# A change to a kernel

A Trainium2 kernel in raw Bass. Each change is traced through the code before it is run; then its result is given, and at the end why.

## The inputs

From the reference program:

~~~python
D_MODEL = 1024
BATCH = 1
SEQ = 256
DEPTH = 1
CHUNK = 64
GMLP_BLOCK = 128
GMLP_GROUPS = 4
GMLP_WIDTH = D_MODEL
GMLP_GROUP_DIM = GMLP_WIDTH // GMLP_GROUPS
SB_HEADS = 16
SB_HEAD_DIM = 64
SB_WIDTH = SB_HEADS * SB_HEAD_DIM
SB_QBLOCK = 128
D_FF = 2816
N_BRANCHES = 2
D_IN = 2 * GMLP_WIDTH + 3 * SB_WIDTH + N_BRANCHES * D_MODEL
EPS = 1e-6
DEPTH_2 = 2
N_MIXERS = 4
HEAD_DIM = 128
GLA_HEADS = 4
GLA_DK = D_MODEL // 2 // GLA_HEADS
GLA_DV = D_MODEL // GLA_HEADS
GLA_GATE_RANK = 16
GLA_GATE_NORMALIZER = 16.0
GLA_COLS = (GLA_HEADS * GLA_DK, GLA_HEADS * GLA_DK, GLA_HEADS * GLA_DV, GLA_HEADS * GLA_DV, GLA_GATE_RANK)
MOBA_HEADS = D_MODEL // HEAD_DIM
MOBA_BLOCK = 256
MOBA_TOPK = 3
MOBA_QCHUNK = 16
MOBA_COLS = (D_MODEL, D_MODEL, D_MODEL)
ROPE_THETA = 500000.0
ROPE_DIM = HEAD_DIM // 4
NEG_INF = -1e30
GDN_HEADS = D_MODEL // HEAD_DIM
GDN_DK = HEAD_DIM
GDN_WIDTH = GDN_HEADS * GDN_DK
GDN_CONV = 4
HGRN_HEADS = 8
HGRN_F_DIM = 128
def setup_inputs(seed=0):
    out = dict(first_inputs(seed))
    for name, value in second_inputs(seed + 1).items():
        if name != "x":
            out[name + "_2"] = value
    return out
def setup_inputs(seed=0):
    import zlib
    import numpy as np
    out = dict(_drawn_inputs(seed))
    spreads = {}
    factors = {'b_gate': 5.086,
     'gmlp_ln_g': 4.105,
     'gmlp_ln_b': 3.698,
     'ff2_norm': 2.933,
     'gla_b_gk_2': 8.0,
     'gla_norm_g_2': 8.0}
    for name, (base, spread) in spreads.items():
        noise = np.random.default_rng([zlib.crc32(name.encode()), seed]).standard_normal(out[name].shape)
        drawn = base * np.exp(spread * noise) if base else spread * noise
        out[name] = __import__('jax').numpy.asarray(drawn.astype(out[name].dtype))
    for name, factor in factors.items():
        out[name] = (out[name] * factor).astype(out[name].dtype)
    return out
~~~

## The kernel

This version passes the check below. Parts that the changes do not touch are left out, as marked.

~~~python
from contextlib import ExitStack
import numpy as np
import concourse.bass as bass
from concourse import mybir
F32 = mybir.dt.float32
FR = mybir.dt.float32r
I32 = mybir.dt.int32
ALU = mybir.AluOpType
ACT = mybir.ActivationFunctionType
AX = mybir.AxisListType.X
P = 128
D = 1024
FF = 2816
NR = 5
NS = 6
# ... lines 16 to 25 left out
def turn_pieces():
    rest, parts = 0.15915494309189533577, []
    for shift in (15, 28, 41, 54):
        part = np.floor(rest * 2.0 ** shift + 0.5) / 2.0 ** shift
# ... lines 30 to 36 left out
def build(nc, x, ff1_norm, ff1_w_gate, ff1_w_up, ff1_w_down, mix_norm, w_in, b_gate, gmlp_ln_g, gmlp_ln_b,
# ... lines 38 to 41 left out
    with ctx:
        sems = {}
        def S(name):
            if name not in sems:
                sems[name] = ctx.enter_context(nc.semaphore("s_" + name))
            return sems[name]
# ... lines 48 to 51 left out
        wh = sb("wh", [P, NS, 1024], FR)
        wl = sb("wl", [P, NS, 1024], FR)
        X = sb("X", [P, 2, D])
        XTH = sb("XTH", [P, 8, 256], FR)
        XTL = sb("XTL", [P, 8, 256], FR)
        gbc = sb("gbc", [P, D])
        bbc = sb("bbc", [P, D])
        SC = sb("SC", [P, 4, 512])
        ident = sb("ident", [P, P])
# ... lines 61 to 68 left out
        ps = ctx.enter_context(nc.psum_tensor("ps", [P, 8, 512], F32))
# ... lines 70 to 78 left out
        gcol = st[:, 72:80]
# ... lines 80 to 190 left out
        def wh_of(j):
            return wh[:, place[j], :] if place[j] < NS else wh2[:, place[j] - NS, :]
        def wl_of(j):
            return wl[:, place[j], :] if place[j] < NS else wl2[:, place[j] - NS, :]
# ... lines 195 to 209 left out
        def bank_of(name, t):
            return 2 * (blocks[name][0] % 2) + t
# ... lines 212 to 247 left out
        for half in range(2):
# ... lines 249 to 257 left out
        for half in range(2):
# ... lines 259 to 263 left out
        for key in (("la", 0), ("la", 1), "dec"):
# ... lines 265 to 271 left out
        for half in range(2):
# ... lines 273 to 286 left out
        plan_aux_h("f4")
        def aux_bank(key):
            return aux_table[key][0]
        def filled(key):
            return S("filled"), aux_table[key][1]
        def emptied(key):
            sem, count = aux_table[key][3]
# ... lines 294 to 299 stand in the diff
            return slice(t * P, (t + 1) * P)
        def cols(half):
            return slice(512 * half, 512 * half + 512)
        def hsl(half):
            return slice(4 * half, 4 * half + 4)
        SCALED = (1, 2, 3)
        def load_chunk(e, j):
            src, n, width, k0 = chunks[j]
            if j >= NR:
                e.wait_ge(S("wl"), j - NR + 1)
            e.dma_start(raw[:, j % NR, 0:n * width].rearrange("p (k n) -> p k n", k=n), src).then_inc(
                S(f"raw{j % NR}"), 16)
        def sp_program(e):
            def load_half(j, h):
# ... lines 314 to 322 stand in the diff
            e.dma_start(X[:, 1, :], x[0, P:2 * P, :]).then_inc(S("x1"), 16)
            for j in range(HALVES, len(chunks)):
                load_chunk(e, j)
            for t in range(2):
                for h in range(2):
                    e.wait_ge(S(f"xg{t}{h}"), 7)
                    e.dma_start(out[0, rows(t), cols(h)], X[:, t, cols(h)]).then_inc(S("stored"), 16)
            e.wait_ge(S("stored"), 64)
        pe_seen = {"fills": 0}
        def pe_last_fill(key, ins):
            pe_seen["fills"] += 1
            assert aux_table[key][1] == pe_seen["fills"], key
            ins.then_inc(S("filled"), 1)
        def pe_wait_free(e, key):
            for sem, count in filter(None, aux_table[key][2]):
                e.wait_ge(S(sem), count)
        def pe_turn(e, key, srcs):
            pe_wait_free(e, key)
            for i, src in enumerate(srcs):
                ins = e.transpose(ps[:, aux_bank(key), i * P:(i + 1) * P], src, ident[:, :])
            pe_last_fill(key, ins)
        def pe_turn_x(e, stage, t, half):
            key = ("x", stage, t, half)
            if stage == 1:
                e.wait_ge(S("x1" if t else f"x0{half}"), 16)
            else:
                e.wait_ge(S(f"xg{t}{half}"), stage - 1)
            if stage in SCALED[1:]:
                pe_turn(e, key, [SC[:, 2 * t + half, rows(i)] for i in range(4)])
            else:
                pe_turn(e, key, [X[:, t, half * 512 + i * P:half * 512 + (i + 1) * P] for i in range(4)])
        def wait_parts(key_of):
            def wait(e, part, t, kt):
                if kt % 4 == 0:
                    if part == "h":
                        e.wait_ge(*high(key_of(t, kt // 4)))
                    else:
                        e.wait_ge(*emptied(key_of(t, kt // 4)))
            return wait
        def wait_x(stage):
# ... lines 363 to 376 stand in the diff
            o = ps[:, bank_of(name, t), 0:width]
            if k0 == 0 and ev_count[name, t] > 1:
                e.wait_ge(S(f"ev{bank_of(name, t)}"), ev_count[name, t] - 1)
            for c in range(n):
                kt, w = k0 + c, slice(c * width, (c + 1) * width)
                if t == 0 and j < HALVES:
                    e.wait_ge(S("wh" if c else "wh_first"), j + 1)
                elif t == 0 and c == 0:
                    e.wait_ge(S("wh"), j + 1)
                if wait:
                    wait(e, "h", t, kt)
                e.matmul(o, lh[:, kt, rows(t)], high[:, w], start=kt == 0, stop=False)
                if t == 0 and j < HALVES:
                    e.wait_ge(S("wl" if c else "wl_first"), j + 1)
                elif t == 0 and c == 0:
                    e.wait_ge(S("wl"), j + 1)
                e.matmul(o, lh[:, kt, rows(t)], low[:, w], start=False, stop=False)
            for c in range(n):
                kt, w = k0 + c, slice(c * width, (c + 1) * width)
                if wait:
                    wait(e, "l", t, kt)
                ins = e.matmul(o, ll[:, kt, rows(t)], high[:, w], start=False, stop=kt == kts - 1)
            if t == 1:
                ins.then_inc(S("used"), 1)
            elif j == end - 1:
                ins.then_inc(S("mm0"), 1)
        def pe_gemm(e, name, lh, ll, wait=None, tail=0):
            b, at, end, width, kts = blocks[name]
            tail = min(tail, end - at)
            for j in range(at, end - tail):
                for t in range(2):
                    yield t, j - at
                    pe_products(e, name, t, j, lh, ll, wait)
                yield None
            if tail:
                for t in range(2):
                    for j in range(end - tail, end):
                        yield t, j - at
                        pe_products(e, name, t, j, lh, ll, wait)
                yield None
        def pe_plain(e, name, lh, ll, wait=None, tail=0, side=()):
            for now in pe_gemm(e, name, lh, ll, wait, tail):
                if now is None:
# ... lines 420 to 425 stand in the diff
        def pe_last(e, name, lh, ll, stage, wait=None, tail=4):
            b, at, end, width, kts = blocks[name]
            for now in pe_gemm(e, name, lh, ll, wait, tail):
                if now == (1, end - at - 1) and stage in FIRST:
                    for t, h in FIRST[stage]:
                        pe_turn_x(e, stage, t, h)
                yield now
        def pe_ffn(e, f, stage, halves):
            HH, HL, SG, HB = ffn_tiles[f]
            def turn_h(cb, n):
                for t in range(2):
                    e.wait_ge(*ev(f"{f}u{512 * cb}", t))
                    pe_turn(e, ("h", f, cb, t), [HB[:, (2 * cb + t) % 4, rows(k)] for k in range(n // P)])
            wait_h = wait_parts(lambda t, cb: ("h", f, cb, t))
            before = None
            for cb, (c0, n) in enumerate(CBS):
                if cb == 0:
                    pe_first(e, f"{f}g0", stage, halves)
                else:
                    for i, now in enumerate(pe_gemm(e, f"{f}g{c0}", XTH, XTL)):
                        if now == (0, 1):
                            turn_h(*before)
                pe_plain(e, f"{f}u{c0}", XTH, XTL)
                before = (cb, n)
            for now in pe_gemm(e, f"{f}d0", HH, HL, wait_h):
                if now == (0, 1):
                    turn_h(*before)
            for now in pe_last(e, f"{f}d1", HH, HL, stage + 1, None, 5):
                if now == (0, 1) and f == "f1":
                    for t, h in EARLY:
                        pe_turn_x(e, 2, t, h)
        def pe_mixer(e):
            done = set()
            e.wait_ge(S("const"), CONSTS)
            def run(name, lh=XTH, ll=XTL, wait=None, tail=0, side=()):
                pe_plain(e, name, lh, ll, wait, tail, side)
# ... lines 462 to 466 left out
            def mix(half):
                for t in range(2):
                    key = ("mix", t, half)
                    pe_wait_free(e, key)
                    e.wait_ge(*emptied("ws"))
# ... lines 472 to 477 left out
            def turn_ya(half):
                for t in range(2):
                    e.wait_ge(*emptied(("mix", t, half)))
# ... lines 481 to 492 left out
            def attention():
# ... lines 494 to 516 left out
                def scores(k):
                    key, m = ("z", k), k % 2
                    pe_wait_free(e, key)
                    e.wait_ge(*emptied(("qk", k)))
# ... lines 521 to 568 left out
            def wait_yb(e, part, t, kt):
                if t == 0:
                    e.wait_ge(S("yh" if part == "h" else "yl"), kt + 1)
# ... lines 572 to 576 left out
            for now in pe_gemm(e, "wb0", YBH, YBL, wait_yb):
# ... lines 578 to 587 left out
            for now in pe_gemm(e, "wo0", YAH, YAL, wait_parts(lambda t, half: ("m", t, half)), 4):
# ... lines 589 to 594 left out
        def pe_gla(e):
# ... lines 596 to 600 left out
            e.wait_ge(S(f"ev{bank_of('low', 0)}"), ev_count["low", 0] - 1)
            e.wait_ge(S("wl"), at + 1)
# ... lines 603 to 613 left out
            def gates():
                yield
                for t in range(2):
                    key = ("la", t)
                    pe_wait_free(e, key)
# ... lines 619 to 625 left out
                pe_wait_free(e, "dec")
# ... lines 627 to 636 left out
                for t in range(2):
                    for tag, sums in (("cum", cumL), ("suf", sufL)):
                        pe_wait_free(e, (tag, t))
# ... lines 640 to 647 left out
                def head_scores(h):
                    key = ("st", h)
                    pe_wait_free(e, key)
                    if h == 0:
                        for t in range(2):
                            e.wait_ge(*emptied(("qdt", t)))
                            e.wait_ge(*emptied(("kit", t)))
# ... lines 655 to 666 left out
                    pe_wait_free(e, key)
# ... lines 668 to 674 left out
                def head_out(h):
# ... lines 676 to 679 left out
                    e.wait_ge(*emptied(("kv", h)))
# ... lines 681 to 707 left out
            for now in pe_gemm(e, "go0", GTH, GTL, wait_parts(lambda t, half: ("o", t, half)), 2):
# ... lines 709 to 712 left out
        def pe_moba(e):
            done, pt, ot = set(), set(), set()
            def heads():
# ... lines 716 to 721 left out
                for i in range(8 + 1):
                    if i < 8:
                        m, key = i % 2, ("mz", i)
                        pe_wait_free(e, key)
                        e.wait_ge(*emptied(("mqk", i)))
# ... lines 727 to 743 left out
            def values():
                for h0 in range(0, 8, 2):
# ... lines 746 to 753 left out
                    for h in range(h0, h0 + 2):
                        e.wait_ge(*emptied(("mpt", h)))
# ... lines 756 to 762 left out
            def wait_ot(e, part, t, kt):
                if kt % 2 == 0 and t == 0:
                    e.wait_ge(S("vh" if part == "h" else "vl"), kt // 2 + 1)
            side = []
            pe_first(e, "mq0", 6, LAST[6])
            pe_plain(e, "mk0", XTH, XTL)
            done.add("mk0")
            side.append(heads())
            for name in ("mq1", "mk1", "mv0", "mv1"):
                pe_plain(e, name, XTH, XTL, side=side)
# ... lines 773 to 775 left out
            for now in pe_gemm(e, "mo0", OTH, OTL, wait_ot):
                if now is None:
                    advance(side)
                else:
                    while not {2 * now[1], 2 * now[1] + 1} <= ot:
                        advance(side)
            for now in pe_last(e, "mo1", OTH, OTL, 7):
                if now is None:
                    advance(side)
# ... lines 785 to 799 stand in the diff
            pe_gla(e)
            pe_ffn(e, "f3", 5, LAST[5])
            pe_moba(e)
            pe_ffn(e, "f4", 7, LAST[7])
        def act_program(e):
            at_chunk = {"next": 0, "step": 0, "own": 0, "rows": 0, "squares": None}
            def own(ins):
# ... lines 807 to 809 left out
            def high_to(last):
                while at_chunk["next"] <= min(last, len(chunks) - 1):
# ... lines 812 to 816 left out
                    e.activation(wh_of(j)[:, 0:m], raw[:, j % NR, 0:m], ACT.Copy).then_inc(S("wh"), 1)
# ... lines 818 to 841 left out
                    yield None
            def no_readout(name, tail=0, side=()):
                for t in block(name, tail):
                    if t is None:
                        advance(side)
            def split(key, dst, src):
# ... lines 848 to 854 stand in the diff
                    e.wait_ge(*filled(key))
                    for k in range(4 * half, 4 * half + 4):
                        turned = high_x(key, k)
                    turned.then_inc(high(key)[0], 1)
                    return
                split(key, XTH[:, hsl(half), rows(t)], aux4(key))
            def squares(t, half, *updated):
# ... lines 862 to 864 left out
                at_chunk["rows"] += half
                ins = e.activation(SQ, X[:, t, cols(half)], ACT.Square, accum_out=ss[:, 2 * t + half:2 * t + half + 1])
                if half == 0:
                    at_chunk["squares"] = (S("act"), own(ins))
                else:
                    ins.then_inc(S("sq"), 1)
                    at_chunk["squares"] = (S("sq"), at_chunk["rows"])
# ... lines 872 to 876 left out
            def ffn(f, stage, halves, rs_stage, side):
                HH, HL, SG, HB = ffn_tiles[f]
                left = list(halves)
                def split_h(cb, n):
                    for t in range(2):
                        key = ("h", f, cb, t)
                        m = n // P
                        split(key, HH[:, 4 * cb:4 * cb + m, rows(t)], aux4(key)[:, 0:m, :])
                before = None
                for cb, (c0, n) in enumerate(CBS):
                    name = f"{f}g{c0}"
                    steps = 0
                    for t in block(name, 4 if cb == 0 else 0):
                        if t is None:
                            if cb > 0 and steps == 0:
                                split_h(*before)
                            steps += 1
                            advance(side)
                            continue
                        if cb == 0 and t == 0:
# ... lines 897 to 902 stand in the diff
                        e.wait_ge(*product(name, t))
                        if cb > 0:
                            e.wait_ge(*ev(f"{f}u{CBS[cb - 1][0]}", t))
                        if rs_stage:
                            e.wait_ge(S(f"rs{t}"), rs_stage)
                        e.activation(SG[:, t, 0:n], ps[:, bank_of(name, t), 0:n], ACT.Silu,
                                     scale=rs[:, t:t + 1] if rs_stage else 1.0).then_inc(ev(name, t)[0], 1)
# ... lines 910 to 933 left out
            def rotary():
                ang, a2, a1, a0, al, acc, pr, rd = [a[:, :, :] for a in rot]
                e.wait_ge(S("turns"), 1)
                e.activation(a1, pr, ACT.Sin, scale=6.2831854820251465).then_inc(S("sin"), 1)
                e.wait_ge(S("turns"), 2)
                e.activation(a0, a2, ACT.Sin, scale=6.2831854820251465).then_inc(S("cos"), 1)
            def rotary_steps():
                for _ in range(11):
                    yield
                rotary()
            def mixer():
                done = set()
                def plain(name, dst, half, side):
                    for t in block(name):
                        if t is None:
                            advance(side)
                        elif t == 0:
                            e.wait_ge(*product(name, t))
                            e.activation(dst[:, t, cols(half)], ps[:, bank_of(name, t), :], ACT.Copy,
                                         scale=rs[:, t:t + 1]).then_inc(ev(name, t)[0], 1)
                    done.add(name)
                def gelu(name, dst, half, t):
                    e.wait_ge(*product(name, t))
                    e.activation(dst[:, t, cols(half)], ps[:, bank_of(name, t), :], ACT.Gelu,
                                 scale=rs[:, t:t + 1]).then_inc(ev(name, t)[0], 1)
# ... lines 959 to 974 left out
                for t in block("u0"):
                    if t is not None:
                        if t == 0:
                            e.wait_ge(*emptied("ws"))
# ... lines 979 to 988 left out
                for t in block("q0"):
# ... lines 990 to 993 left out
                    elif t == 0:
                        e.wait_ge(*product("q0", 0))
                        e.activation(Q[:, 0, cols(0)], ps[:, bank_of("q0", 0), :], ACT.Copy,
                                     scale=rs[:, 0:1]).then_inc(ev("q0", 0)[0], 1)
# ... lines 998 to 1000 left out
                def attention():
                    def copy_pair(k):
# ... lines 1003 to 1005 left out
                        e.activation(QK[:, k % 2, :], ps[:, aux_bank(("qk", k)), :], ACT.Copy).then_inc(
# ... lines 1007 to 1009 left out
                    for k in range(8 + 1):
# ... lines 1011 to 1027 left out
                        if k < 8:
                            if k > 0:
                                e.wait_ge(S("spl"), k)
                            e.wait_ge(*emptied(("z", k)))
# ... lines 1032 to 1043 left out
                        if k < 8:
# ... lines 1045 to 1047 left out
                            e.activation(SPH[:, :], SP_, ACT.Copy).then_inc(S("sph"), 1)
                        more()
                        yield
                        if k > 0:
                            e.wait_ge(S("y"), k)
                            e.activation(YBH[:, k - 1, :], ps[:, 7, 0:256], ACT.Copy).then_inc(S("yh"), 1)
# ... lines 1054 to 1092 left out
            def gla():
                done = set()
                def copy_first(name, dst, at):
                    e.wait_ge(*product(name, 0))
                    e.activation(dst[:, 0, at], ps[:, bank_of(name, 0), :], ACT.Copy).then_inc(ev(name, 0)[0], 1)
# ... lines 1098 to 1108 left out
                def gates():
                    yield
                    for t in range(2):
                        e.wait_ge(*emptied(("la", t)))
# ... lines 1113 to 1120 left out
                    e.activation(DEC[:, :, :, :].rearrange("p t h c -> p (t h c)"), ps[:, aux_bank("dec"), 0:16],
                                 ACT.Exp).then_inc(emptied("dec")[0], 1)
# ... lines 1123 to 1125 left out
                    for t in range(2):
# ... lines 1127 to 1133 left out
                        e.activation(E1[:, 1, :], ps[:, b, :], ACT.Exp, scale=-1.0).then_inc(
                            emptied(("cum", t))[0], 1)
                        e.wait_ge(*filled(("suf", t)))
                        e.activation(KE[:, t, :], ps[:, b2, :], ACT.Exp).then_inc(emptied(("suf", t))[0], 1)
                        yield
                        for tag, dst in (("qdt", QDT), ("kit", KIT)):
                            e.wait_ge(*filled((tag, t)))
                            e.activation(dst[:, :, rows(t)], aux4((tag, t)), ACT.Copy).then_inc(
                                emptied((tag, t))[0], 1)
                        yield
                    def head_scores(h):
# ... lines 1145 to 1148 left out
                        e.activation(SS[:, m, 0, :], ps[:, aux_bank(("kv", h)), 0:256], ACT.Copy).then_inc(
# ... lines 1150 to 1181 left out
                for half in range(2):
                    name = f"gg{half}"
                    for t in block(name):
                        if t is None:
                            advance(side)
                        else:
                            e.wait_ge(*product(name, t))
                            e.activation(GG[:, t, cols(half)], ps[:, bank_of(name, t), :], ACT.Silu).then_inc(
# ... lines 1190 to 1200 left out
            def moba():
                done, pt, ot = set(), set(), set()
                parts = (slice(0, P), slice(P, 384))
                def copy_first(name, dst, half):
                    e.wait_ge(*product(name, 0))
                    e.activation(dst[:, 0, cols(half)], ps[:, bank_of(name, 0), :], ACT.Copy).then_inc(
                        ev(name, 0)[0], 1)
                def heads():
                    def copy_head(i):
# ... lines 1210 to 1212 left out
                        e.activation(QKT[:, i % 2, :], ps[:, aux_bank(("mqk", i)), :], ACT.Copy).then_inc(
# ... lines 1214 to 1216 left out
                    for i in range(8 + 1):
# ... lines 1218 to 1223 left out
                        if i > 0:
                            key = ("mpt", i - 1)
                            e.wait_ge(*filled(key))
                            e.activation(PT[:, i - 1, :], ps[:, aux_bank(key), 0:384], ACT.Copy).then_inc(
# ... lines 1228 to 1238 left out
                def values():
                    for h0 in range(0, 8, 2):
# ... lines 1241 to 1243 left out
                        e.activation(OTH[:, h0:h0 + 2, :].rearrange("p a n -> p (a n)"), ps[:, 6 + h0 // 2 % 2, :],
                                     ACT.Copy).then_inc(S("vh"), 1)
# ... lines 1246 to 1258 left out
                for name, dst, half in (("mq1", MQ, 1), ("mk1", MK, 1), ("mv0", MV, 0), ("mv1", MV, 1)):
                    for t in block(name):
                        if t is None:
                            advance(side)
                        elif t == 0:
# ... lines 1264 to 1268 left out
                for j in range(at, end):
                    high_to(lead(j - 2, 2 if j > at + 1 else 0))
                    at_chunk["step"] = j
                    for _ in range(2):
# ... lines 1273 to 1275 left out
                for t in block("mo1", 4):
                    if t is None:
                        advance(side)
                    elif t == 1:
                        first_x(7)
                while side:
                    advance(side)
# ... lines 1283 to 1289 stand in the diff
                e.activation(wh_of(j)[:, cols(h)], raw[:, j, cols(h)], ACT.Copy).then_inc(S("wh" if h else "wh_first"), 1)
            key = ("x", 1, 0, 0)
            e.wait_ge(*filled(key))
            for k in range(2):
                high_x(key, k).then_inc(S("x_high"), 1)
                high_half(0, k)
            high_x(key, 2)
            high_x(key, 3).then_inc(high(key)[0], 1)
# ... lines 1298 to 1314 left out
        def dve_program(e):
# ... lines 1316 to 1321 left out
            def low_to(last):
                while at_chunk["next"] <= min(last, len(chunks) - 1):
                    j = at_chunk["next"]
                    m = chunks[j][1] * chunks[j][2]
                    e.wait_ge(S("wh"), j + 1)
                    e.tensor_tensor(wl_of(j)[:, 0:m], raw[:, j % NR, 0:m], wh_of(j)[:, 0:m].bitcast(F32),
                                    ALU.subtract).then_inc(S("wl"), 1)
# ... lines 1329 to 1354 left out
                for t in block(name, tail):
                    if t is None:
                        advance(side)
            def product_of(name, t):
                e.wait_ge(*product(name, t))
                return ps[:, bank_of(name, t), 0:blocks[name][3]]
# ... lines 1361 to 1374 stand in the diff
            def first_x(stage):
                for r, h in FIRST.get(stage, ()):
                    low_x(stage, r, h)
            def scaled_x(t, half):
                e.tensor_tensor(SC[:, 2 * t + half, :], X[:, t, cols(half)], gbc[:, cols(half)], ALU.mult).then_inc(
                    S(f"xg{t}{half}"), 1)
# ... lines 1381 to 1384 left out
            def full_rms(t):
                e.wait_ge(S("sq"), 6 + t + 1)
                own(e.tensor_scalar(rs[:, t:t + 1], ss[:, 2 * t:2 * t + 1], ss[:, 2 * t + 1:2 * t + 2], 1.0 / D,
                                    ALU.add, ALU.mult))
# ... lines 1389 to 1392 left out
                for half in range(2):
                    e.scalar_tensor_tensor(X[:, t, cols(half)], X[:, t, cols(half)], rs[:, t:t + 1], gbc[:, cols(half)],
                                           ALU.mult, ALU.mult).then_inc(S(f"xg{t}{half}"), 1)
            def layer_norm(name, t, half, stage):
                e.wait_ge(*ev(name, t))
                own(e.bn_stats(bn[:, t, half, :], X[:, t, cols(half)]))
# ... lines 1399 to 1405 left out
                for h in range(2):
                    own(e.scalar_tensor_tensor(X[:, t, cols(h)], X[:, t, cols(h)], mv[:, t, 0:1], gbc[:, cols(h)],
                                               ALU.subtract, ALU.mult))
# ... lines 1409 to 1411 left out
                for h in range(2):
                    e.scalar_tensor_tensor(X[:, t, cols(h)], X[:, t, cols(h)], rs[:, t:t + 1], bbc[:, cols(h)],
                                           ALU.mult, ALU.add).then_inc(S(f"xg{t}{h}"), 1)
            def residual(name, t, half, stage):
                o = product_of(name, t)
                e.scalar_tensor_tensor(X[:, t, cols(half)], X[:, t, cols(half)], ALPHA, o, ALU.mult, ALU.add).then_inc(
                    ev(name, t)[0], 1)
                layer_norm(name, t, half, stage)
            def ffn(f, stage, halves, side):
# ... lines 1421 to 1428 left out
                for cb, (c0, n) in enumerate(CBS):
# ... lines 1430 to 1439 left out
                    for t in block(name):
# ... lines 1441 to 1445 left out
                        if stage in SCALED:
                            ins = e.scalar_tensor_tensor(dst, o, rs[:, t:t + 1], SG[:, t, 0:n], ALU.mult, ALU.mult)
                        else:
                            ins = e.tensor_tensor(dst, o, SG[:, t, 0:n], ALU.mult)
                        ins.then_inc(ev(name, t)[0], 1)
                    before = (cb, n)
                def down(half, t):
# ... lines 1453 to 1457 left out
                    if f == "f1" and half == 0:
                        for sem in (("x00", "x01") if t == 0 else ("x1",)):
                            e.wait_ge(S(sem), 16)
                    e.scalar_tensor_tensor(X[:, t, cols(half)], o, 0.5, X[:, t, cols(half)], ALU.mult, ALU.add).then_inc(
# ... lines 1462 to 1486 left out
            def rotary():
# ... lines 1488 to 1522 left out
                e.tensor_tensor(pr, acc, rd, ALU.subtract).then_inc(S("turns"), 1)
# ... lines 1524 to 1528 left out
                e.tensor_tensor(a2, acc, rd, ALU.subtract).then_inc(S("turns"), 1)
# ... lines 1530 to 1535 left out
            def mixer():
                done = set()
                def second(name, dst, half):
                    o = product_of(name, 1)
                    e.tensor_scalar(dst[:, 1, cols(half)], o, rs[:, 1:2], None, ALU.mult).then_inc(ev(name, 1)[0], 1)
# ... lines 1541 to 1547 left out
                def group_norms(half, t):
# ... lines 1549 to 1564 left out
                    for i, c in groups:
                        ins = e.scalar_tensor_tensor(VG[:, t, c], VG[:, t, c], LNB[:, i, 0:1], bbc[:, c],
# ... lines 1567 to 1581 left out
                def mixed(half):
                    for t in range(2):
# ... lines 1584 to 1588 left out
                        for g in range(2):
                            gg = 2 * half + g
                            c = slice(256 * gg, 256 * gg + 256)
                            ins = e.scalar_tensor_tensor(U[:, t, c], ps[:, aux_bank(key), 256 * g:256 * g + 256],
# ... lines 1593 to 1731 left out
            def gla():
# ... lines 1733 to 1749 left out
                def gates():
# ... lines 1751 to 1767 left out
                    for t in range(2):
# ... lines 1769 to 1772 left out
                        e.wait_ge(*emptied(("suf", t)))
                        e.wait_ge(*ev("gk", t))
                        e.tensor_tensor(KE[:, t, :], KG[:, t, :], KE[:, t, :], ALU.mult).then_inc(S("ke"), 1)
                        e.wait_ge(S("ke"), t + 1)
                        e.tensor_tensor(KG[:, t, :], KG[:, t, :], E1[:, 1, :], ALU.mult).then_inc(S("ki"), 1)
                        yield
                        yield
                    def head_scores(h):
# ... lines 1781 to 1785 left out
                        e.tensor_scalar(STm[:, m, :, :].rearrange("p a b -> p (a b)"), ps[:, aux_bank(key), 0:P],
                                        BIG, -BIG, ALU.min, ALU.max).then_inc(emptied(key)[0], 1)
                        e.wait_ge(*emptied(key))
                        for t in range(2):
                            for r in (0, 64):
                                ins = e.tensor_tensor(STm[r:r + 64, m, t, :], STm[r:r + 64, m, t, :],
# ... lines 1792 to 1796 left out
                        e.wait_ge(*emptied("dec"))
                        e.scalar_tensor_tensor(SS[:, m, 1, :], SS[:, m, 0, :], DEC[:, 0, h, 1:2], ps[:, 6, 0:256],
                                               ALU.mult, ALU.add).then_inc(S("kv6"), 1)
                        e.wait_ge(S("kv6"), h + 1)
                        e.scalar_tensor_tensor(SS[:, m, 2, :], SS[:, m, 1, :], DEC[:, 1, h, 0:1],
                                               ps[:, aux_bank(key), 256:512], ALU.mult, ALU.add).then_inc(
                            emptied(key)[0], 1)
                    def head_out(h):
# ... lines 1805 to 1808 left out
                        for t in range(2):
                            i = 2 * h + t
                            e.scalar_tensor_tensor(O[:, t, vs], ps[:, 7, 256 * t:256 * t + 256], OS[:, i, 1:2],
                                                   gbc[:, vs], ALU.mult, ALU.mult).then_inc(S("og"), 1)
                    def half_out(half):
                        e.wait_ge(S("og"), 4 * half + 4)
                        for t in range(2):
                            e.wait_ge(*ev(f"gg{half}", t))
                            e.tensor_tensor(O[:, t, cols(half)], O[:, t, cols(half)], GG[:, t, cols(half)],
                                            ALU.mult).then_inc(S("oo"), 1)
# ... lines 1819 to 1855 left out
            def moba():
# ... lines 1857 to 1859 left out
                def copy_second(name, dst, half):
                    o = product_of(name, 1)
                    e.tensor_copy(dst[:, 1, cols(half)], o).then_inc(ev(name, 1)[0], 1)
                def rope(name, dst, half, count):
# ... lines 1864 to 1876 left out
                    for t in range(2):
                        e.tensor_tensor(x1[:, t], r0[:, t], r1[:, t], ALU.subtract)
                        ins = e.tensor_tensor(x2[:, t], r2[:, t], r3[:, t], ALU.add)
                    ins.then_inc(S("rope"), 1)
                def heads():
                    scale = 128.0 ** -0.5
                    yield
                    for i in range(8 + 1):
                        m = i % 2
                        if i < 8:
# ... lines 1887 to 1890 left out
                            e.scalar_tensor_tensor(PR[:, m, :], ps[:, aux_bank(key), 0:384], scale, neg2[:, :],
                                                   ALU.mult, ALU.add).then_inc(emptied(key)[0], 1)
                            e.wait_ge(*emptied(key))
# ... lines 1894 to 1896 left out
                            e.tensor_scalar(mx[:, i, 2:4], mx[:, i, 0:2], -1.0, None, ALU.mult).then_inc(S("mx"), 1)
# ... lines 1898 to 1914 left out
                def values():
                    for h0 in range(0, 8, 2):
# ... lines 1917 to 1920 left out
                        e.tensor_tensor(OTL[:, h0:h0 + 2, :].rearrange("p a n -> p (a n)"), ps[:, 6 + h0 // 2 % 2, :],
                                        top.bitcast(F32), ALU.subtract).then_inc(S("vl"), 1)
# ... lines 1923 to 1925 left out
                for t in block("mq0", 4):
                    if t == 0:
                        for r, h in LAST[6]:
                            low_x(6, r, h)
                    elif t == 1:
# ... lines 1931 to 1938 left out
                for name, dst, half, count in (("mq1", MQ, 1, 2), ("mk1", MK, 1, 3), ("mv0", MV, 0, None),
                                               ("mv1", MV, 1, None)):
                    for t in block(name):
                        if t is None:
                            advance(side)
                        elif t == 1:
# ... lines 1945 to 1967 left out
                while side:
                    advance(side)
            def low_half(j, h):
                top = wh_of(j)[:, cols(h)]
                e.wait_ge(S("wh" if h else "wh_first"), j + 1)
                e.tensor_tensor(wl_of(j)[:, cols(h)], raw[:, j, cols(h)], top.bitcast(F32), ALU.subtract).then_inc(
# ... lines 1974 to 1980 stand in the diff
            for j in range(2, HALVES):
                for h in range(2):
                    low_half(j, h)
            at_chunk["next"] = HALVES
            ffn("f1", 1, [(1, 0), (1, 1)], [rotary()])
            mixer()
# ... lines 1987 to 1991 left out
        def pool_program(e):
# ... lines 1993 to 2010 left out
            def recip_sqrt(dst, src, scale, eps, n):
                own(e.tensor_scalar(dst, src, scale, eps, ALU.mult, ALU.add))
# ... lines 2013 to 2128 left out
~~~

## The check

Each version is built for the chip and then run in the instruction-level simulator with its race detector on. The run must end, and the outputs must be finite and agree with the reference within bounds. A version can fail by a data race, a semaphore race, a deadlock, NaN or inf, wrong values, a read of memory that it has not written, or a refusal by the build. The simulator fills memory that was never written with NaN and refuses most reads of bytes that still belong to an earlier tile.

## Change 1, to the kernel above

~~~diff
--- before.py
+++ after.py
@@ -294,6 +294,10 @@
             return S(sem), count
         def high(key):
             return S(f"hi{aux_table[key][0]}"), aux_table[key][4]
+        def turned_piece(key, k):
+            if key == ("x", 1, 0, 0) and k < 2:
+                return ps[:, 7 - k, P:2 * P]
+            return aux4(key)[:, k % 4, :]
         def aux4(key):
             return ps[:, aux_bank(key), :].rearrange("p (k n) -> p k n", k=4)
         def rows(t):
@@ -314,9 +318,9 @@
                 src = chunks[j][0]
                 e.dma_start(raw[:, j, cols(h)], src[:, h, :]).then_inc(S(f"raw{j}" if h else f"raw{j}first"), 16)
             e.dma_start(X[:, 0, cols(0)], x[0, 0:P, cols(0)]).then_inc(S("x00"), 16)
-            load_half(0, 0)
+            for h in range(2):
+                load_half(0, h)
             e.dma_start(X[:, 0, cols(1)], x[0, 0:P, cols(1)]).then_inc(S("x01"), 16)
-            load_half(0, 1)
             for j in range(1, HALVES):
                 for h in range(2):
                     load_half(j, h)
@@ -363,14 +367,30 @@
             whole = wait_parts(lambda t, half: ("x", stage, t, half))
             def wait_first(e, part, t, kt):
                 if t == 0 and kt < 2:
-                    if part == "h":
-                        e.wait_ge(S("x_high"), kt + 1)
-                    elif kt == 0:
-                        whole(e, "l", t, 0)
+                    e.wait_ge(S("x_high" if part == "h" else "x_low"), kt + 1)
                 else:
-                    whole(e, part, t, 0 if part == "h" and t == 0 and kt == 2 else kt)
+                    whole(e, part, t, 0 if t == 0 and kt == 2 else kt)
             return wait_first if stage == 1 else whole
+        def idle(e, n):
+            for _ in range(n):
+                e.matmul(ps[:, 3, 0:P], ident[:, :], ident[:, :], start=True, stop=True)
+        def pe_first_products(e, name, wait):
+            o = ps[:, bank_of(name, 0), :]
+            for kt in range(2):
+                w = cols(kt)
+                e.wait_ge(S("wh" if kt else "wh_first"), 1)
+                wait(e, "h", 0, kt)
+                e.matmul(o, XTH[:, kt, rows(0)], wh_of(0)[:, w], start=kt == 0, stop=False)
+                if kt == 0:
+                    idle(e, 1)
+                e.wait_ge(S("wl" if kt else "wl_first"), 1)
+                e.matmul(o, XTH[:, kt, rows(0)], wl_of(0)[:, w], start=False, stop=False)
+                wait(e, "l", 0, kt)
+                e.matmul(o, XTL[:, kt, rows(0)], wh_of(0)[:, w], start=False, stop=False)
         def pe_products(e, name, t, j, lh, ll, wait):
+            if t == 0 and j == 0:
+                pe_first_products(e, name, wait)
+                return
             b, at, end, width, kts = blocks[name]
             _, n, _, k0 = chunks[j]
             high, low = wh_of(j), wl_of(j)
@@ -420,6 +440,8 @@
                     advance(side)
         def pe_first(e, name, stage, halves):
             for now in pe_gemm(e, name, XTH, XTL, wait_x(stage), 4):
+                if now == (0, 1) and stage == 1:
+                    pe_turn_x(e, 1, 0, 1)
                 if now == (0, 3):
                     for t, h in halves:
                         pe_turn_x(e, stage, t, h)
@@ -785,15 +807,17 @@
             while side:
                 advance(side)
         def pe_program(e):
-            def idle(n):
-                for _ in range(n):
-                    e.matmul(ps[:, 6, 0:P], ident[:, :], ident[:, :], start=True, stop=True)
             e.wait_ge(S("const"), 2)
-            idle(3)
+            idle(e, 3)
             e.wait_ge(S("grow"), 16)
-            e.transpose(ps[:, 7, 0:8], SC[0:8, 0, 0:P], ident[0:8, 0:8]).then_inc(S("gturn"), 1)
-            for h in range(2):
-                pe_turn_x(e, 1, 0, h)
+            e.transpose(ps[:, 2, 0:8], SC[0:8, 0, 0:P], ident[0:8, 0:8]).then_inc(S("gturn"), 1)
+            key = ("x", 1, 0, 0)
+            e.wait_ge(S("x00"), 16)
+            pe_wait_free(e, key)
+            for k in range(4):
+                ins = e.transpose(turned_piece(key, k), X[:, 0, rows(k)], ident[:, :])
+            pe_last_fill(key, ins)
+            idle(e, 4)
             pe_ffn(e, "f1", 1, [(1, 0), (1, 1)])
             pe_mixer(e)
             pe_ffn(e, "f2", 3, LAST[3])
@@ -848,7 +872,7 @@
                 e.wait_ge(*filled(key))
                 e.activation(dst, src, ACT.Copy).then_inc(high(key)[0], 1)
             def high_x(key, k):
-                return e.activation(XTH[:, k, rows(key[2])], aux4(key)[:, k % 4, :], ACT.Copy, scale=gcol[:, k:k + 1])
+                return e.activation(XTH[:, k, rows(key[2])], turned_piece(key, k), ACT.Copy, scale=gcol[:, k:k + 1])
             def split_x(stage, t, half):
                 key = ("x", stage, t, half)
                 if stage == 1:
@@ -897,6 +921,7 @@
                             while left:
                                 split_x(stage, *left.pop(0))
                             if f == "f1":
+                                e.wait_ge(S("x_low"), 2)
                                 for r in range(2):
                                     for h in range(2):
                                         squares(r, h, S("x1" if r else f"x0{h}"), 16)
@@ -1283,7 +1308,7 @@
             e.dma_start(SC[0:8, 0, 0:P], ff1_norm[0].rearrange("(k p) -> k p", p=P)).then_inc(S("grow"), 16)
             tables("silu_and_others")
             e.wait_ge(S("gturn"), 1)
-            e.activation(gcol, ps[:, 7, 0:8], ACT.Copy).then_inc(S("gcol"), 1)
+            e.activation(gcol, ps[:, 2, 0:8], ACT.Copy).then_inc(S("gcol"), 1)
             e.wait_ge(S("gcol"), 1)
             def high_half(j, h):
                 e.wait_ge(S(f"raw{j}" if h else f"raw{j}first"), 16)
@@ -1361,14 +1386,16 @@
             def low(key, dst, src, top):
                 e.wait_ge(*high(key))
                 e.tensor_tensor(dst, src, top.bitcast(F32), ALU.subtract).then_inc(emptied(key)[0], 1)
+            def low_piece(key, k):
+                t = key[2]
+                return e.scalar_tensor_tensor(XTL[:, k, rows(t)], turned_piece(key, k), gcol[:, k:k + 1],
+                                              XTH[:, k, rows(t)].bitcast(F32), ALU.mult, ALU.subtract)
             def low_x(stage, t, half):
                 key = ("x", stage, t, half)
                 if stage == 1:
                     e.wait_ge(*high(key))
-                    for i in range(4):
-                        k = 4 * half + i
-                        ins = e.scalar_tensor_tensor(XTL[:, k, rows(t)], aux4(key)[:, i, :], gcol[:, k:k + 1],
-                                                     XTH[:, k, rows(t)].bitcast(F32), ALU.mult, ALU.subtract)
+                    for k in range(4 * half, 4 * half + 4):
+                        ins = low_piece(key, k)
                     ins.then_inc(emptied(key)[0], 1)
                     return
                 low(key, XTL[:, hsl(half), rows(t)], aux4(key), XTH[:, hsl(half), rows(t)])
@@ -1974,7 +2001,11 @@
                     S("wl" if h else "wl_first"), 1)
             for h in range(2):
                 low_half(0, h)
-            low_x(1, 0, 0)
+                e.wait_ge(S("x_high"), h + 1)
+                low_piece(("x", 1, 0, 0), h).then_inc(S("x_low"), 1)
+            e.wait_ge(*high(("x", 1, 0, 0)))
+            low_piece(("x", 1, 0, 0), 2)
+            low_piece(("x", 1, 0, 0), 3).then_inc(emptied(("x", 1, 0, 0))[0], 1)
             for h in range(2):
                 low_half(1, h)
             low_x(1, 0, 1)
~~~

### Trace

1. Hunks in order.
 - `turned_piece` sends pieces 0 and 1 of `("x", 1, 0, 0)` to `ps[:, 7 - k, P:2 * P]` (banks 7 and 6). Other pieces stay in `aux4(key)`.
 - SP issues both halves of chunk 0 before `x01`.
 - `wait_first` uses a new semaphore `x_low`. `idle` moves up and writes bank 3. `pe_first_products` replaces the generic code for t = 0, j = 0.
 - `pe_first` turns `(0, 1)` at step `(0, 1)`.
 - `pe_program` puts the gain transpose in bank 2, turns piece by piece, and adds `idle(e, 4)`.
 - ACT: `high_x` reads `turned_piece`, `squares` come after `x_low` ≥ 2, and `gcol` is read from bank 2.
 - DVE: `low_piece` is factored out. The start-up runs low_half(0,0), piece 0, low_half(0,1), piece 1, then pieces 2 and 3.

2. SP hunk. The DMAs keep their own semaphores: `x00`, `raw0first`, `raw0`, `x01`. `x01` has a single 16-increment, and its waiters still wait for 16. Only issue order changes, and no waiter on SP depends on it at this point.

3. Does the early return lose an increment? The generic code ends with `if t == 1: ... "used"` and `elif j == end - 1: ... "mm0"`. The special case is t = 0, j = 0. The block has 8 kt in chunks of two, so it ends at j = 3 (the existing trigger `(0, 3)` agrees). Neither increment belongs to t = 0, j = 0. The skipped `ev` wait needs `ev_count > 1`, which the very first block does not meet. `cols(kt)` gives 0:512 and 512:1024, which is the width used by `high_half(0, h)`.

4. Are the products complete? For kt = 0: H·wh with `start=True`, H·wl, L·wh. For kt = 1 the same three follow with `start=False`. That is six matmuls, as before, in another order. Only the first clears written bits in bank 0. `idle(e, 1)` stands between them with `start=True`, but into bank 3. The Trainium skill's PSUM page limits a first matmul's clear to its own 2 KiB bank, so bank 0's partial sum survives.

5. Waits in that block. kt = 0: `wh_first` ≥ 1, `x_high` ≥ 1, `wl_first` ≥ 1, `x_low` ≥ 1. kt = 1: `wh` ≥ 1, `x_high` ≥ 2, `wl` ≥ 1, `x_low` ≥ 2. Writers: `high_half(0, k)` increments `wh_first` then `wh`, `low_half(0, h)` increments `wl_first` then `wl`, ACT gives `x_high` 1 and 2, and DVE gives `x_low` 1 and 2. For t = 1, j = 0 there is no weight wait, but PE has already met them all.

6. Do later kt of t = 0 still wait? j = 1, kt = 2: the "h" part maps to `whole(e, "h", 0, 0)`, the high count of `(0, 0)`. The "l" part now maps to `whole(e, "l", 0, 0)`, its emptied count, which covers pieces 2 and 3. kt = 3 adds no wait but follows on PE. kt = 4 waits on `(0, 1)` as before, and t = 1 goes through `whole` unchanged. The wait removed from kt = 0 therefore reappears at kt = 2.

7. Does moving the turn of `(0, 1)` make a cycle? With tail 4 the generator yields (0,0), (0,1), (0,2), (0,3), (1,0) and so on. The turn precedes j = 1, and its result is needed at j = 2 (kt = 4). Before it, PE needs `x_low` ≥ 2. DVE reaches that after `low_half(0, 0)`, `x_high` ≥ 1, `low_half(0, 1)` and `x_high` ≥ 2. ACT gives these in the printed order: high_x 0, high_half 0, high_x 1, high_half 1. Past the `gturn` and `gcol` waits of the gain copy, ACT needs only `filled` of `(0, 0)` and the raw DMAs. DVE's later `low_x(1, 0, 1)` stands after all that. No cycle appears. ACT lines 1298 to 1314 are left out, but they come after these increments.

8. Fill numbering. `pe_last_fill` asserts that the count equals the plan. The order remains `(0,0)`, `(0,1)`, `(1,0)`, `(1,1)`. The manual turn calls `pe_last_fill(key, ins)` once, so the counts 1 and 2 still match.

9. Writes of the first turn. `X[:, 0, rows(k)]` for k = 0 to 3 covers columns 0 to 511, guarded by `x00` ≥ 16. Destinations are bank 7 cols 128:256, bank 6 cols 128:256, and the aux bank at pieces 2 and 3. All are fp32 [128,128] outputs inside one bank. `filled` comes from the last transpose, and the tensor-engine page states that matmuls complete in program order, so all four have landed. Every printed reader uses `turned_piece`: `high_x` and `low_piece`.

10. Bank conflicts between ACT and DVE. DVE piece 0 reads bank 7 after `x_high` ≥ 1, while ACT reads bank 6 for piece 1. DVE piece 1 reads bank 6 after `x_high` ≥ 2, while ACT reads the aux bank. DVE pieces 2 and 3 wait `high(key)`, after ACT's last read of it. These are distinct banks at each moment, provided the aux bank of this key is not 6 or 7. The plan is left out. The old code put its gain transpose in 7 and its idle in 6 beside these turns, and other printed code uses 6 and 7 as fixed banks, which suggests aux banks 4 and 5.

11. Bank 2. PE writes it with `gturn`, ACT reads it, then increments and waits `gcol`, then gives `x_high`. PE's next write there is f1u0, t = 0, after waiting `x_high`. That is ordered. Bank 3 has only PE writes until f1u0, t = 1, whose first matmul starts afresh. The gain columns DVE reads are ordered through `gcol` and then `x_high`.

12. Who next touches banks 6 and 7? The definition of `SQ` is left out, but the new `e.wait_ge(S("x_low"), 2)` before `squares` suggests it lies in one of them. If so, DVE's reads end by `x_low` = 2, and DVE gives that only after waiting for `x_high` ≥ 2, so the same wait shows ACT's own piece reads complete. PE's next write to either bank, if any, comes after its own `x_low` ≥ 2 wait. ACT's wait depends on DVE work that needs only earlier ACT increments, so it cannot hang.

13. Operand rules. `low_piece` has one PSUM tensor input, one SBUF tensor and a pointer scalar, the same form as the removed lines. Names: `idle`, `pe_first_products` and `turned_piece` are defined in the enclosing build before being called. `x_low` has one producer, DVE, and `emptied` of `(0, 0)` is still incremented once, on piece 3.

14. Weighing. No printed line shows a fault. The riskiest new access is DVE's read of banks 7 and 6 beside ACT and a later reuse by `squares`. `e.wait_ge(S("x_high"), h + 1)` and `e.wait_ge(S("x_low"), 2)` close it. The residue is the unseen aux bank plan, where a clash would show as a data race. The forecast is that the version passes.

Verdict before the run: it passes the check (chance of passing: 84 in 100).

### Result

The version passed the check. It also gave the right result on a Trainium2 chip.

## Why change 1 passed

A near version failed with a data race:

~~~text
PsumBankConflict: PSUM bank conflict (core 0): DVE READ(ps) and the earlier Activation READ(ps) both use PSUM bank 4, partitions 0-31, and nothing orders them: the earlier instruction is Activation instruction #8 and engine DVE is only synchronized with Activation instructions through #4.
Prior Instruction I-8299 : ACT Activation out=[dt.float32r@XTH_set+768:[[2048, 128], [1, 128]]] in=[dt.float32@ps_set+2432:[[4096, 128], [1, 128]], 0, dt.float32@st_set+75:[[96, 128], [1, 1]], 0] func=ActivationFunctionType.Copy  update:S[s_hi4]++1
[cut]
~~~

From that version to this one:

~~~diff
--- before.py
+++ after.py
@@ -295,4 +295,8 @@
         def high(key):
             return S(f"hi{aux_table[key][0]}"), aux_table[key][4]
+        def turned_piece(key, k):
+            if key == ("x", 1, 0, 0) and k < 2:
+                return ps[:, 7 - k, P:2 * P]
+            return aux4(key)[:, k % 4, :]
         def aux4(key):
             return ps[:, aux_bank(key), :].rearrange("p (k n) -> p k n", k=4)
@@ -370,5 +374,5 @@
         def idle(e, n):
             for _ in range(n):
-                e.matmul(ps[:, 6, 0:P], ident[:, :], ident[:, :], start=True, stop=True)
+                e.matmul(ps[:, 3, 0:P], ident[:, :], ident[:, :], start=True, stop=True)
         def pe_first_products(e, name, wait):
             o = ps[:, bank_of(name, 0), :]
@@ -807,6 +811,11 @@
             idle(e, 3)
             e.wait_ge(S("grow"), 16)
-            e.transpose(ps[:, 7, 0:8], SC[0:8, 0, 0:P], ident[0:8, 0:8]).then_inc(S("gturn"), 1)
-            pe_turn_x(e, 1, 0, 0)
+            e.transpose(ps[:, 2, 0:8], SC[0:8, 0, 0:P], ident[0:8, 0:8]).then_inc(S("gturn"), 1)
+            key = ("x", 1, 0, 0)
+            e.wait_ge(S("x00"), 16)
+            pe_wait_free(e, key)
+            for k in range(4):
+                ins = e.transpose(turned_piece(key, k), X[:, 0, rows(k)], ident[:, :])
+            pe_last_fill(key, ins)
             idle(e, 4)
             pe_ffn(e, "f1", 1, [(1, 0), (1, 1)])
@@ -864,5 +873,5 @@
                 e.activation(dst, src, ACT.Copy).then_inc(high(key)[0], 1)
             def high_x(key, k):
-                return e.activation(XTH[:, k, rows(key[2])], aux4(key)[:, k % 4, :], ACT.Copy, scale=gcol[:, k:k + 1])
+                return e.activation(XTH[:, k, rows(key[2])], turned_piece(key, k), ACT.Copy, scale=gcol[:, k:k + 1])
             def split_x(stage, t, half):
                 key = ("x", stage, t, half)
@@ -913,4 +922,5 @@
                                 split_x(stage, *left.pop(0))
                             if f == "f1":
+                                e.wait_ge(S("x_low"), 2)
                                 for r in range(2):
                                     for h in range(2):
@@ -1299,5 +1309,5 @@
             tables("silu_and_others")
             e.wait_ge(S("gturn"), 1)
-            e.activation(gcol, ps[:, 7, 0:8], ACT.Copy).then_inc(S("gcol"), 1)
+            e.activation(gcol, ps[:, 2, 0:8], ACT.Copy).then_inc(S("gcol"), 1)
             e.wait_ge(S("gcol"), 1)
             def high_half(j, h):
@@ -1379,5 +1389,5 @@
             def low_piece(key, k):
                 t = key[2]
-                return e.scalar_tensor_tensor(XTL[:, k, rows(t)], aux4(key)[:, k % 4, :], gcol[:, k:k + 1],
+                return e.scalar_tensor_tensor(XTL[:, k, rows(t)], turned_piece(key, k), gcol[:, k:k + 1],
                                               XTH[:, k, rows(t)].bitcast(F32), ALU.mult, ALU.subtract)
             def low_x(stage, t, half):
~~~

The riskiest place is the start-up, where DVE begins on piece 0 after `x_high` reaches 1 while ACT still reads later pieces of the same turned block. The line that keeps it right is `return ps[:, 7 - k, P:2 * P]`: piece 0 lies in bank 7 and piece 1 in bank 6. Pieces 2 and 3 stay in the block's own bank, where DVE enters only after `e.wait_ge(*high(("x", 1, 0, 0)))`, which follows ACT's last read there.

The near version had `aux4(key)[:, k % 4, :]` in both `high_x` and `low_piece`. Its message names ACT instruction #8, reading `ps_set+2432`: 4 × 512 + 384, which is piece 3 in bank 4, with gain `st_set+75`, column 3, and the update of `s_hi4`. DVE was synchronised only through #4, so its read is likely that of piece 0.

The rule comes from the message and from the Trainium skill's PSUM page: two engines may not touch one bank and quadrant together, two reads included, even at different columns. `idle` in bank 3 and the gain in bank 2 take those two kinds of PE write out of banks 6 and 7, which at the start-up then receive only the turned pieces 1 and 0; `e.wait_ge(S("x_low"), 2)` holds `squares` back until DVE has read both pieces.

The trace in hindsight. Step 10 decided it: it compared the ACT and DVE reads bank by bank. Step 10 left the key's aux bank open and guessed "aux banks 4 and 5"; the near version's message puts this block in bank 4, so it meets neither 6 nor 7. Bank 5 is not shown by that message. Step 12 rested on the left-out definition of `SQ`; the pass shows no conflict there, but not where `SQ` lies. Step 7 left ACT's later lines unseen; the run ended, so no deadlock stood there.

To carry over. When a per-block wait is split into per-piece waits so that DVE starts while ACT still reads the block, check that each piece read early lies in a different PSUM bank from the pieces ACT is still reading, since reads alone conflict. Then check who else uses the borrowed banks.
